# A change to a kernel

A Trainium2 kernel in Tile. Each change is traced through the code before it is run; then its result is given, and at the end why.

## The inputs

From the reference program:

~~~python
D_MODEL = 1024
BATCH = 1
SEQ = 512
DEPTH = 2
N_A_LAYERS = DEPTH // 2
N_B_LAYERS = DEPTH - N_A_LAYERS
EPS = 1e-6
NEG_INF = -1e30
GDN_QK_HEADS = 8
GDN_V_HEADS = 16
GDN_HEAD_DIM = 128
GDN_QK_DIM = GDN_QK_HEADS * GDN_HEAD_DIM
GDN_V_DIM = GDN_V_HEADS * GDN_HEAD_DIM
GDN_CONV_DIM = 2 * GDN_QK_DIM + GDN_V_DIM
GDN_IN_DIM = GDN_CONV_DIM + GDN_V_DIM + 2 * GDN_V_HEADS
GDN_CONV_WIDTH = 4
GDN_CHUNK = 64
SWA_Q_HEADS = 16
SWA_KV_HEADS = 4
SWA_GROUP = SWA_Q_HEADS // SWA_KV_HEADS
SWA_HEAD_DIM = 64
SWA_WINDOW = 128
SWA_BLOCK = 128
REL_BUCKETS = 32
REL_MAX_DISTANCE = 128
D_FF = 2816
FFN_CONV_WIDTH = 3
kernel_name = 'hybrid_gdn_swa_yoco'
_drawn_inputs = setup_inputs
def setup_inputs(seed: int = 0) -> dict:
    key = jax.random.key(seed)
    ks = jax.random.split(key, 24)
    f32 = jnp.float32
    def nrm(k, shape, scale):
        return jax.random.normal(k, shape, f32) * scale
    def gain(k, shape):
        return 1.0 + 0.02 * jax.random.normal(k, shape, f32)
    dt = jnp.exp(jax.random.uniform(ks[5], (N_A_LAYERS, GDN_V_HEADS), f32,
                                    minval=math.log(1e-3), maxval=math.log(1e-1)))
    return {
        'x': nrm(ks[0], (BATCH, SEQ, D_MODEL), 1.0),
        'a_norm_w': gain(ks[1], (N_A_LAYERS, D_MODEL)),
        'a_w_in': nrm(ks[2], (N_A_LAYERS, D_MODEL, GDN_IN_DIM), D_MODEL ** -0.5),
        'a_conv_w': nrm(ks[3], (N_A_LAYERS, GDN_CONV_WIDTH, GDN_CONV_DIM), GDN_CONV_WIDTH ** -0.5),
        'a_a_log': jnp.log(jax.random.uniform(ks[4], (N_A_LAYERS, GDN_V_HEADS), f32,
                                              minval=1.0, maxval=16.0)),
        'a_dt_bias': dt + jnp.log(-jnp.expm1(-dt)),
        'a_out_norm_w': gain(ks[6], (N_A_LAYERS, GDN_HEAD_DIM)),
        'a_w_out': nrm(ks[7], (N_A_LAYERS, GDN_V_DIM, D_MODEL), GDN_V_DIM ** -0.5),
        'kv_norm_w': gain(ks[8], (D_MODEL,)),
        'w_kv': nrm(ks[9], (D_MODEL, 2 * SWA_KV_HEADS * SWA_HEAD_DIM), D_MODEL ** -0.5),
        'b_norm_w': gain(ks[10], (N_B_LAYERS, D_MODEL)),
        'b_w_q': nrm(ks[11], (N_B_LAYERS, D_MODEL, SWA_Q_HEADS * SWA_HEAD_DIM), D_MODEL ** -0.5),
        'b_sinks': nrm(ks[12], (N_B_LAYERS, SWA_Q_HEADS), 0.5),
        'b_w_o': nrm(ks[13], (N_B_LAYERS, SWA_Q_HEADS * SWA_HEAD_DIM, D_MODEL),
                     (SWA_Q_HEADS * SWA_HEAD_DIM) ** -0.5),
        'rel_bias_table': nrm(ks[14], (REL_BUCKETS, SWA_Q_HEADS), 0.5),
        'ffn_norm_w': gain(ks[15], (DEPTH, D_MODEL)),
        'ffn_w_up': nrm(ks[16], (DEPTH, D_MODEL, 2 * D_FF), D_MODEL ** -0.5),
        'ffn_conv_w': nrm(ks[17], (DEPTH, FFN_CONV_WIDTH, 2 * D_FF), FFN_CONV_WIDTH ** -0.5),
        'ffn_conv_b': nrm(ks[18], (DEPTH, 2 * D_FF), 0.02),
        'ffn_w_down': nrm(ks[19], (DEPTH, D_FF, D_MODEL), D_FF ** -0.5),
        'final_norm_w': gain(ks[20], (D_MODEL,)),
    }
def setup_inputs(seed=0):
    import zlib
    import numpy as np
    out = dict(_drawn_inputs(seed))
    spreads = {}
    factors = {'a_out_norm_w': 4.357,
     'kv_norm_w': 8.0,
     'b_norm_w': 8.0,
     'b_sinks': 64.0,
     'ffn_norm_w': 2.879,
     'ffn_conv_b': 3.022,
     'final_norm_w': 8.722}
    for name, (base, spread) in spreads.items():
        noise = np.random.default_rng([zlib.crc32(name.encode()), seed]).standard_normal(out[name].shape)
        drawn = base * np.exp(spread * noise) if base else spread * noise
        out[name] = jnp.asarray(drawn.astype(out[name].dtype))
    for name, factor in factors.items():
        out[name] = (out[name] * factor).astype(out[name].dtype)
    return out
~~~

## The kernel

This version passes the check below. Parts that the changes do not touch are left out, as marked.

~~~python
from contextlib import ExitStack
import concourse.bass as bass
import concourse.tile as tile
from concourse import mybir
from concourse.masks import make_identity
from concourse._compat import with_exitstack
F32 = mybir.dt.float32
F32R = mybir.dt.float32r
BF16 = mybir.dt.bfloat16
AF = mybir.ActivationFunctionType
ALU = mybir.AluOpType
AX = mybir.AxisListType
PSUM = bass.MemoryType.PSUM
DRAM = bass.MemoryType.DRAM
P = 128
T = 512
NC = T // P
D = 1024
KD = D // P
EPS = 1e-6
NEG = -1e30
HQK = 8
HV = 16
DFF = 2816
NF = DFF // P
ORDER = [
# ... lines 27 to 32 left out
SHIFT = {"R": 6, "B": -28, "g": -40, "K": -1, "N": 7, "C": -2, "P": -3}
# ... lines 34 to 60 left out
):
    nc = tc.nc
    V, S, G, PE, SP = nc.vector, nc.scalar, nc.gpsimd, nc.tensor, nc.sync
    cp = ctx.enter_context(tc.tile_pool(name="const", bufs=1))
    cp.tile([P, 40], F32, name="gap_x")
    dp = ctx.enter_context(tc.tile_pool(name="scratch", bufs=1, space=DRAM))
    cnt = [0]
    def nm(s):
        cnt[0] += 1
        return f"{s}_{cnt[0]}"
    wpool = ctx.enter_context(tc.tile_pool(name="weights", bufs=1, side="right"))
    psum = ctx.enter_context(tc.tile_pool(name="ps", bufs=1, space=PSUM))
    BANKS = {"d": 3, "g": 2, "s": 2, "p": 1}
    main = ctx.enter_context(tc.tile_pool(name="main", bufs=1))
    PAIRS = {"sy": 4, "nt": 2, "kT": 2, "qT": 2, "at": 2, "ktok": 2, "vt": 2, "pz": 2, "m32": 1}
    ROWS = {
        "xh": 8,
        "xl": 8,
        "acc": 2,
        "sz": 2,
        "va": 2,
        "dt": 4,
        "ol": 1,
        "zl": 1,
# ... lines 85 to 88 left out
        "p6s": 1,
        "gr": 1,
        "f": 3,
    }
    def row(tag, dt=F32, n=T):
        return main.tile([P, n], dt, tag=tag, bufs=ROWS[tag], name=nm(tag))
    def pair(tag, dt=F32):
        return main.tile([P, 2, T], dt, tag=tag, bufs=PAIRS[tag], name=nm(tag))
    def bank(tag):
        return psum.tile([P, T], F32, tag=tag, bufs=BANKS[tag], name=nm(tag))
    def const(shape, dt=F32, s="c"):
        return cp.tile(list(shape), dt, name=nm(s))
    def load_stage(w, r0, kt, c0):
        st = wpool.tile([P, 8, 256], F32, tag="stage", bufs=2, name=nm("stage"))
        SP.dma_start(st[:, :kt, :], tiles_of(w, r0, kt, c0))
        return st
    def tiles_of(w, r0, kt, c0):
        return w[r0 : r0 + kt * P, c0 : c0 + 256].rearrange("(k p) c -> p k c", p=P)
    def cast(st, kt, half, m=P):
        hi = wpool.tile([P, 8, P], F32R, tag="whi", bufs=3, name=nm("whi"))
        lo = wpool.tile([P, 8, P], F32R, tag="wlo", bufs=3, name=nm("wlo"))
        src = st[:, :kt, half * P : half * P + m]
        S.copy(hi[:, :kt, :m], src)
        V.tensor_tensor(lo[:, :kt, :m], src, hi[:, :kt, :m].bitcast(F32), op=ALU.subtract)
        return hi, lo
    def load_rows(w, tags):
        rows = [row(t)[:].rearrange("p (k c) -> p k c", k=2) for t in tags]
        for i, r in enumerate(rows):
            SP.dma_start(r, tiles_of(w, 2 * i * P, 2, 0))
        return rows
    def cast_rows(rows, half):
        w = weights()
        for i, r in enumerate(rows):
            cast_to(w, 2 * i, r[:, :, half * P : half * P + P])
        return w
    def weights():
        return [wpool.tile([P, 8, P], F32R, tag=t, bufs=3, name=nm(t)) for t in ("whi", "wlo")]
    def cast_to(w, at, src):
        n = src.shape[1]
        hi, lo = [t[:, at : at + n, :] for t in w]
        S.copy(hi, src)
        V.tensor_tensor(lo, src, hi.bitcast(F32), op=ALU.subtract)
    def mm3(ps, w, kt, xh, xl, first=True, last=True, m=P):
        hi, lo = w
        done = []
        for k in range(kt):
            PE.matmul(ps, hi[:, k, :m], xh[k], start=first and k == 0, stop=False)
            PE.matmul(ps, hi[:, k, :m], xl[k][:], start=False, stop=False)
            done.append(PE.matmul(ps, lo[:, k, :m], xh[k], start=False, stop=last and k == kt - 1))
        return done
    def split(src, hi, lo):
        S.copy(hi[:], src)
        V.tensor_tensor(lo[:], src, hi[:].bitcast(F32), op=ALU.subtract)
    def split_scaled(src, col, hi, lo):
        S.activation(hi[:], src, AF.Identity, scale=col)
        V.scalar_tensor_tensor(lo[:], src, col, hi[:].bitcast(F32), op0=ALU.mult, op1=ALU.subtract)
    def behind(later, earlier):
        info = mybir.DependencyInfo(mybir.DependencyClass.NoSync, mybir.DependencyReason.DATA)
        tc.add_manual_dep(later.ins, earlier.ins.name, info, reason="order of issue")
    def together(makes, *after):
        first = None
        for make in makes:
            if first is None:
                first = make()
                for a in after:
                    behind(first, a)
            else:
                with tc.high_priority(JUMP):
                    behind(make(), first)
    JUMP = 4000000
    def turn_row(ps, src, *after):
        cut = [slice(c * P, (c + 1) * P) for c in range(NC)]
        together([lambda cs=cs: PE.transpose(ps[:, cs], src[:, cs], ident[:]) for cs in cut], *after)
    xs = []
    for c in range(NC):
        xt = main.tile([P, D], F32, tag="sy", bufs=4, name=nm("xt"))
        SP.dma_start(xt[:], x[0, c * P : (c + 1) * P, :])
        xs.append(xt)
    win = a_w_in[0]
    first = wpool.tile([P, 8, 256], F32, tag="stage", bufs=2, name=nm("stage"))
    for i in range(2):
        cs = slice(HQK * P + i * P, HQK * P + (i + 1) * P)
        SP.dma_start(first[:, :, i * P : (i + 1) * P], win[:, cs].rearrange("(k p) c -> p k c", p=P))
    held_stage = {HQK * P: first}
    ident = const([P, P], s="ident")
    make_identity(nc, ident[:])
    identr = const([P, P], F32R, s="identr")
    S.copy(identr[:], ident[:])
    ones = const([P, P], s="ones")
    V.memset(ones[:], 1.0)
    epsc = const([P, 1], s="eps")
    V.memset(epsc[:], EPS)
    onec = ones[:, 0:1]
    warm = const([P, 1], s="warm")
    S.activation(warm[:], epsc[:], AF.Sqrt)
    def columns(parts, n, s, q=SP, tag="acc", place="g"):
        st = row(tag, n=P)
        r = 0
        for ap in parts:
            k = ap.shape[0]
            q.dma_start(st[r : r + k, :], ap)
            r += k
        ps = bank(place)
        PE.transpose(ps[:, :n], st[:n, :], ident[:n, :n])
        t = const([P, n], s=s)
        V.tensor_copy(t[:], ps[:, :n])
        return t
# ... lines 196 to 207 left out
    NA, NFFN, NKV, NB, CB = 0, 8, 24, 32, 40
    for c in range(NC):
        junk = main.tile([P, D], F32, tag="nt", bufs=2, name=nm("junk"))
        r = const([P, 1], s="rx")
        S.activation(junk[:], xs[c], AF.Square, accum_out=r[:])
        S.activation(r[:], r[:], AF.Sqrt, bias=epsc[:, 0:1], scale=1.0 / D)
        V.reciprocal(r[:], r[:])
        V.tensor_scalar(xs[c][:], xs[c][:], r[:, 0:1], None, op0=ALU.mult)
    xh, xl = [], []
    for k in range(KD):
        ps = bank("g") if k % 2 else bank("s")
        for c in range(NC):
            PE.transpose(ps[:, c * P : (c + 1) * P], xs[c][:, k * P : (k + 1) * P], ident[:])
        h, l = row("xh", F32R), row("xl", F32R)
        split_scaled(ps[:], norm_c[:, NA + k : NA + k + 1], h, l)
# ... lines 223 to 225 left out
    def conv_silu(ps, t, o):
        acc = row("acc")
        S.activation(acc[:], ps[:], AF.Identity, scale=cw_c[:, 96 + t : 97 + t])
        for d in range(1, 4):
            col = cw_c[:, 32 * (3 - d) + t : 32 * (3 - d) + t + 1]
            V.scalar_tensor_tensor(acc[:, d:], ps[:, : T - d], col, acc[:, d:], op0=ALU.mult, op1=ALU.add)
        S.activation(o, acc[:], AF.Silu)
        return o
    st = [{} for _ in range(4)]
    passes = {}
    def project(c0, i):
        if c0 not in held_stage:
            held_stage[c0] = load_stage(win, 0, 8, c0)
        ps = bank("d")
        passes[c0 + P * i] = mm3(ps[:], cast(held_stage[c0], 8, i), KD, xh, xl)
        return ps
    def key_proj(g, i):
        if i == 0:
            st[g]["k"] = pair("kT")
        conv_silu(project(HQK * P + 256 * g, i), 8 + 2 * g + i, st[g]["k"][:, i, :])
    key_proj(0, 0)
    wpool.tile([P, 120], F32, tag="gap", bufs=1, name="gap_w")
    QKV = 2 * HQK * P + HV * P
    gst = wpool.tile([P, 8, 256], F32, tag="stage", bufs=2, name=nm("gst"))
# ... lines 250 to 252 left out
    S.dma_start(gst[:, :, 32:48], win[:, c_b + 16 : c_b + 32].rearrange("(k p) c -> p k c", p=P))
    gw = cast(gst, KD, 0, m=48)
    gps = bank("d")
    mm3(gps[:48, :], gw, KD, xh, xl, m=48)
    gp16 = const([48, 2], s="gp16")
    SP.dma_start(gp16[32:48, 0:1], a_a_log.rearrange("a h -> h a"))
    SP.dma_start(gp16[32:48, 1:2], a_dt_bias.rearrange("a h -> h a"))
    nega = const([48, 1], s="nega")
    S.activation(nega[32:48, :], gp16[32:48, 0:1], AF.Exp)
    V.tensor_scalar(nega[32:48, :], nega[32:48, :], -1.0, None, op0=ALU.mult)
    R = row("sz")
    G.memset(R[0:80, :], 0.0)
    dtb = gp16[32:48, 1:2]
    sp_a = row("va")
    S.activation(R[0:16, :], gps[0:16, :], AF.Sigmoid)
    S.activation(sp_a[32:48, :], gps[32:48, :], AF.Abs, bias=dtb)
    S.activation(sp_a[32:48, :], sp_a[32:48, :], AF.Exp, scale=-1.0)
    S.activation(sp_a[32:48, :], sp_a[32:48, :], AF.Ln, bias=ones[32:48, 0:1])
    sp_r = row("va")
    S.activation(sp_r[32:48, :], gps[32:48, :], AF.Relu, bias=dtb)
    V.tensor_tensor(sp_a[32:48, :], sp_a[32:48, :], sp_r[32:48, :], op=ALU.add)
    V.tensor_scalar(sp_r[32:48, :], sp_a[32:48, :], nega[32:48, 0:1], None, op0=ALU.mult)
    for c in range(NC):
        cs = slice(c * P, (c + 1) * P)
        V.tensor_tensor_scan(R[32:48, cs], ones[32:48, 0:P], sp_r[32:48, cs], 0.0, op0=ALU.mult, op1=ALU.add)
    for c in range(NC):
        cs = slice(c * P, (c + 1) * P)
        V.tensor_scalar(
            R[64:80, cs], R[32:48, cs], -1.0, R[32:48, c * P + P - 1 : c * P + P], op0=ALU.mult, op1=ALU.add
        )
    gr = row("gr", F32R)[:, :]
    G.memset(gr.bitcast(F32), 0.0)
    S.copy(gr[0:16, :], R[32:48, :])
    ghi2 = row("sz", F32R)
    S.copy(ghi2[32:48, :], R[32:48, :])
    V.tensor_tensor(gr[32:48, :], R[32:48, :], ghi2[32:48, :].bitcast(F32), op=ALU.subtract)
    sk = const([P, 16], s="sk")
    G.memset(sk[:], 0.0)
    G.affine_select(sk[:], sk[:], pattern=[[-1, 16]], compare_op=ALU.not_equal, fill=1.0, base=0, channel_multiplier=1)
    G.affine_select(sk[:], sk[:], pattern=[[-1, 16]], compare_op=ALU.not_equal, fill=1.0, base=-32, channel_multiplier=1)
    skr = const([P, 16], F32R, s="skr")
    S.copy(skr[:], sk[:])
    mneg = row("acc", n=P)
    G.memset(mneg[:], 0.0)
    G.affine_select(
        mneg[:],
        mneg[:],
        pattern=[[1, P]],
        compare_op=ALU.is_ge,
        fill=-(2.0**100),
        base=0,
        channel_multiplier=-1,
    )
    mnegr = const([P, P], F32R, s="mnegr")
    S.copy(mnegr[:], mneg[:])
    gtp = bank("g")
    turned_gates = [
        PE.transpose(gtp[:, c * 80 : c * 80 + 80], R[0:80, c * P : (c + 1) * P], ident[0:80, 0:80])
        for c in range(NC)
    ]
    gt = const([P, NC, 80], s="gt")
    S.copy(gt[:], gtp[:, 0 : NC * 80].rearrange("p (c r) -> p c r", c=NC))
    def hc(ap):
        return ap.rearrange("p c h -> p h c")
    beta_t, gc_t, gd_t = hc(gt[:, :, 0:16]), hc(gt[:, :, 32:48]), hc(gt[:, :, 64:80])
    ngc = const([P, 16, NC], s="ngc")
    V.tensor_scalar(ngc[:], gc_t, -1.0, None, op0=ALU.mult)
    egc = const([P, 16, NC], s="egc")
    S.activation(egc[:], gc_t, AF.Exp)
    negegc = const([P, 16, NC], s="negegc")
    V.tensor_scalar(negegc[:], egc[:], -1.0, None, op0=ALU.mult)
    egd = const([P, 16, NC], s="egd")
    S.activation(egd[:], gd_t, AF.Exp)
    gl16 = const([P, 16, NC], s="gl16")
    V.tensor_tensor(gl16[:], gc_t, gd_t, op=ALU.add)
    egl = const([P, 16, NC], s="egl")
    S.activation(egl[:], gl16[:], AF.Exp)
    Xg = main.tile([P, 4, T], F32, tag="Xg", bufs=1, name="Xg")
    G.memset(Xg[:], 0.0)
    pz = [pair("pz")[:, 0, 0:256] for _ in range(2)]
    tmp6 = row("p6s")
    sso = const([P, 16, NC], s="sso")
    f_c = const([P, 16, NC], s="fc")
    sse = const([P, 2, 8, NC], s="sse")
    nk = const([P, 8, NC], s="nk")
    rk2 = const([P, 8, NC], s="rk2")
    brk = const([P, 16, NC], s="brk")
    kap = const([P, 16, NC], s="kap")
    nd = dp.tile([4, 4, NC, 4, 32, 32], F32, name="nd")
    td = dp.tile([4, 4, NC, 4, 32, 32], F32, name="td")
    od = dp.tile([4, P, NC, T], F32, name="od")
    zd = dp.tile([HV, P, T], F32, name="zd")
    yd = dp.tile([HV, P, T], F32, name="yd")
# ... lines 346 to 358 left out
    def key_norms(g):
        pr = slice(2 * g, 2 * g + 2)
        st[g]["kk"] = pair("m32")
        for i in range(2):
            kT = st[g]["k"][:, i, :]
            ps = bank("g")
            cut = [slice(c * P, (c + 1) * P) for c in range(NC)]
            together([lambda cs=cs: PE.matmul(ps[:, cs], kT[:, cs], kT[:, cs], start=True, stop=True) for cs in cut])
            S.copy(st[g]["kk"][:, i, :], ps[:])
            diag = row("va")
            d3 = diag[:].rearrange("p (c t) -> p c t", c=NC)
            V.tensor_tensor(
                d3,
                ps[:].rearrange("p (c t) -> p c t", c=NC),
                ident[:].unsqueeze(1).to_broadcast([P, NC, P]),
                op=ALU.mult,
            )
            V.tensor_reduce(sse[:, 0, 2 * g + i, :], d3, axis=AX.X, op=ALU.add)
        V.tensor_scalar(sse[:, 0, pr, :], sse[:, 0, pr, :], EPS, None, op0=ALU.add)
        V.reciprocal(rk2[:, pr, :], sse[:, 0, pr, :])
        S.activation(nk[:, pr, :], sse[:, 0, pr, :], AF.Sqrt)
        for i in range(2):
            hs = slice(4 * g + 2 * i, 4 * g + 2 * i + 2)
            V.tensor_tensor(
                brk[:, hs, :],
                beta_t[:, hs, :],
                rk2[:, 2 * g + i : 2 * g + i + 1, :].to_broadcast([P, 2, NC]),
                op=ALU.mult,
            )
            V.tensor_tensor(kap[:, hs, :], brk[:, hs, :], egd[:, hs, :], op=ALU.mult)
    def key_products(g, i):
        st[g]["nt", i] = pair("nt")
        for j in range(2):
            hh = 2 * i + j
            h = 4 * g + hh
            ps = bank("g")
            PE.matmul(ps[:], skr[:, h : h + 1].to_broadcast([P, P]), gr, start=True, stop=False)
            PE.matmul(
                ps[:].rearrange("p (c t) -> p c t", c=NC),
                identr[:],
                mnegr[:].unsqueeze(1).to_broadcast([P, NC, P]),
                start=False,
                stop=True,
            )
            dt = row("dt")
            for c in range(NC):
                cs = slice(c * P, (c + 1) * P)
                S.activation(dt[:, cs], ps[:, cs], AF.Exp, bias=ngc[:, h, c : c + 1])
            d3 = dt[:].rearrange("p (c t) -> p c t", c=NC)
            V.tensor_tensor(d3, d3, brk[:, h, :].unsqueeze(2).to_broadcast([P, NC, P]), op=ALU.mult)
            nt = st[g]["nt", i][:, j, :]
            V.tensor_tensor(nt, st[g]["kk"][:, i, :], dt[:], op=ALU.mult)
            for b in range(4):
                bs = slice(32 * b, 32 * b + 32)
                SP.dma_start(
                    nd[g, hh, :, b, :, :].rearrange("n s c -> s n c"),
                    nt[bs, :].rearrange("p (n c) -> p n c", n=NC)[:, :, bs],
                )
            st[g]["dt", hh] = dt
    def query_proj(g, i):
        if i == 0:
            st[g]["q"] = pair("qT")
        conv_silu(project(256 * g, i), 2 * g + i, st[g]["q"][:, i, :])
    def query_norms(g):
        for i in range(2):
            ps = bank("g")
            junk = row("va")
            turn_row(ps, st[g]["q"][:, i, :])
            for c in range(NC):
                cs = slice(c * P, (c + 1) * P)
                S.activation(junk[:, cs], ps[:, cs], AF.Square, accum_out=sse[:, 1, 2 * g + i, c : c + 1])
        pr = slice(2 * g, 2 * g + 2)
        V.tensor_scalar(sse[:, 1, pr, :], sse[:, 1, pr, :], EPS, None, op0=ALU.add)
    def query_products(g, i):
        pq = bank("g")
        k, q = st[g]["k"][:, i, :], st[g]["q"][:, i, :]
        cut = [slice(c * P, (c + 1) * P) for c in range(NC)]
        together([lambda cs=cs: PE.matmul(pq[:, cs], k[:, cs], q[:, cs], start=True, stop=True) for cs in cut])
        at = pair("at")
        for j in range(2):
            V.tensor_tensor(at[:, j, :], pq[:], st[g]["dt", 2 * i + j][:], op=ALU.mult)
            st[g]["at", 2 * i + j] = at[:, j, :]
    def key_tokens(g, i):
        ps = bank("g")
        turn_row(ps, st[g]["k"][:, i, :])
        kt = pair("ktok")
        for j in range(2):
            V.tensor_tensor(
                kt[:, j, :].rearrange("p (c t) -> p c t", c=NC),
                ps[:].rearrange("p (c t) -> p c t", c=NC),
                kap[:, 4 * g + 2 * i + j, :].unsqueeze(2).to_broadcast([P, NC, P]),
                op=ALU.mult,
            )
            st[g]["kt", 2 * i + j] = kt[:, j, :]
    def value_proj(g, hh):
        i, j = hh // 2, hh % 2
        v = row("va")
        conv_silu(project(2 * HQK * P + 512 * g + 256 * i, j), 16 + 4 * g + hh, v[:])
        if j == 0:
            st[g]["vt", i] = pair("vt")
        ps = bank("g")
        turn_row(ps, v)
        vt = st[g]["vt", i][:, j, :]
        for c in range(NC):
            cs = slice(c * P, (c + 1) * P)
            S.activation(vt[:, cs], ps[:, cs], AF.Copy, scale=nk[:, 2 * g + i, c : c + 1])
        st[g]["v", hh] = vt
    def solve(g, part):
        if part == 0:
            N = main.tile([64, 32, 32], F32, tag="sy", bufs=4, name=nm("sN"))
            Tm = main.tile([64, 32, 32], F32, tag="sy", bufs=4, name=nm("sT"))
# ... lines 470 to 474 left out
        N, Tm = st[g]["N"], st[g]["T"]
        for s in range(8 * part, min(8 * part + 8, 31)):
            n, m = 31 - s, s + 1
            tv = tmp6[0:64, : n * m].rearrange("p (a b) -> p a b", a=n)
            V.tensor_tensor(
                tv,
                N[:, s, s + 1 : 32].unsqueeze(2).to_broadcast([64, n, m]),
                Tm[:, s : s + 1, 0:m].to_broadcast([64, n, m]),
                op=ALU.mult,
            )
# ... lines 485 to 494 left out
    def levels(g, pr):
        Yt = pair("sy")
        X = Xg[:, 2 * pr : 2 * pr + 2, :]
# ... lines 498 to 503 left out
        for c in range(8):
            ks = slice(32 * c, 32 * c + 32)
            PE.matmul(p1[32:64, ks], n4[0:32, c, 32:64], x4[0:32, c, 0:32], start=True, stop=True)
            PE.matmul(p1[96:128, ks], n4[64:96, c, 96:128], x4[64:96, c, 64:96], start=True, stop=True)
        S.copy(z[32:64, :], p1[32:64, 0:256])
        S.copy(z[96:128, :], p1[96:128, 0:256])
        p3 = bank("s")
        for c in range(8):
            ks = slice(32 * c, 32 * c + 32)
            PE.matmul(p3[32:64, ks], y4[32:64, c, 32:64], z[32:64, ks], start=True, stop=True)
            PE.matmul(p3[64:96, ks], z[96:128, ks], y4[96:128, c, 96:128], start=True, stop=True)
            PE.matmul(p3[0:32, ks], z[32:64, ks], y4[32:64, c, 32:64], start=True, stop=True)
        blocks = lambda ps, r: ps[r : r + 32, 0:256].rearrange("p (n j) -> p n j", n=8)
        V.tensor_scalar(x4[32:64, :, 0:32], blocks(p3, 32), -1.0, None, op0=ALU.mult)
        V.tensor_scalar(y4[0:32, :, 32:64], blocks(p3, 0), -1.0, None, op0=ALU.mult)
        V.tensor_scalar(y4[64:96, :, 96:128], blocks(p3, 64), -1.0, None, op0=ALU.mult)
        half = lambda c: slice(64, 128) if c % 2 == 0 else slice(0, 64)
        other = lambda c: half(c + 1)
        w64 = lambda c: slice(64 * (c // 2), 64 * (c // 2) + 64)
        p6 = bank("p")
        for c in range(8):
            PE.matmul(p6[half(c), w64(c)], n4[0:64, c, 64:128], x4[0:64, c, 0:64], start=True, stop=True)
        p6s = tmp6
        for c in range(2):
            S.copy(p6s[64:128, 256 * c : 256 * c + 256], p6[half(c), 0:256])
        p7 = bank("s")
        for c in range(8):
            k = 256 * (c % 2) + 64 * (c // 2)
            PE.matmul(p7[other(c), w64(c)], p6s[64:128, k : k + 64], y4[64:128, c, 64:128], start=True, stop=True)
        for c in range(2):
            yb = y4[0:64, c : 8 : 2, 64:128]
# ... lines 535 to 539 left out
    def scan(g, c):
        w = st[g]
        S0 = w.get("S")
        cs = slice(c * P, (c + 1) * P)
        hj = [(h, slice(h * P, (h + 1) * P)) for h in range(4)]
        last = []
# ... lines 546 to 616 left out
    def gate_proj(h):
        ps = project(QKV + 256 * (h // 2), h % 2)
        sz = row("sz")
        S.activation(sz[:], ps[:], AF.Silu)
        SP.dma_start(zd[h], sz[:])
# ... lines 622 to 639 left out
    rb = dp.tile([16, 384], F32, name="rb")
    sink = const([P, 16], s="sink")
    nsink = const([P, 16], s="nsink")
    def bias_rows():
        SP.dma_start(sink[:], b_sinks[0:1, :].to_broadcast([P, 16]))
        V.tensor_scalar(nsink[:], sink[:], -1.0, None, op0=ALU.mult)
        oh_t = row("gr")
        SP.dma_start(oh_t[0:32, 0:P], onehot)
        SP.dma_start(oh_t[0:32, P : P + 16], rel_bias_table)
        rp = bank("g")
        PE.matmul(rp[0:16, 0:P], oh_t[0:32, P : P + 16], oh_t[0:32, 0:P], start=True, stop=True)
        rv = row("zl")
        V.memset(rv[0:16, 0:384], NEG)
        V.tensor_copy(rv[0:16, P - 1 : 2 * P - 1], rp[0:16, 0:P])
        SP.dma_start(rb[:], rv[0:16, 0:384])
    JOBS = {
# ... lines 656 to 669 left out
    base = tc.cur_priority
# ... lines 671 to 687 left out
    ROLES = {
# ... lines 689 to 702 left out
    YROLE = ["kT", "qT", "nt", "nt", "sy", "sy", "kT", "qT", "sy", "sy", "at", "at", "ktok", "ktok", "vt", "vt"]
    turn = {}
    def nxt(role, tags):
        turn[role] = turn.get(role, -1) + 1
        return tags[turn[role] % len(tags)]
    def r2(role, dt=F32):
        return row(nxt(role, ROLES[role]), dt)
    def wide(role):
        return pair(nxt("wide", YROLE), F32R)
    def third_stage():
        return main.tile([P, 6, 256], F32, tag="st3", bufs=1, name=nm("st3"))
# ... lines 714 to 725 left out
    h4 = main.tile([P, 4, T], F32, tag="Xg", bufs=1, name="h4")
# ... lines 727 to 733 left out
    xrows += [row("f")[:] for _ in range(2)]
    for m in range(KD):
        x3 = xrows[m].rearrange("p (c e) -> p c e", c=NC)
        SP.dma_start(x3, x[0, :, m * P : (m + 1) * P].rearrange("(c p) e -> p c e", p=P))
        pt = bank("g")
        turn_row(pt, xrows[m])
        S.copy(hT[m], pt[:])
    for m2 in range(KD // 2):
        sts = [load_stage(a_w_out[0], 1024 * u, 8, 256 * m2) for u in range(2)]
        for j in range(2):
            m = 2 * m2 + j
            ps = bank("d")
            for u in range(2):
# ... lines 747 to 749 left out
    def rstd_cols(h):
        acc = None
        for k in range(KD):
            sq = r2("sum" if acc is None else "hsq")
            S.activation(sq[:], h[k], AF.Square)
            if acc is None:
                acc = sq
            else:
                V.tensor_tensor(acc[:], acc[:], sq[:], op=ALU.add)
        ps = bank("g")
        for c in range(NC):
            PE.matmul(ps[:, c : c + 1], acc[:, c * P : (c + 1) * P], onec, start=True, stop=True)
        rt = const([P, NC], s="rt")
        S.activation(rt[:], ps[:, 0:NC], AF.Sqrt, bias=epsc[:, 0:1], scale=1.0 / D)
        V.reciprocal(rt[:], rt[:])
        return rt
    def rstd_rows(h):
        rt = rstd_cols(h)
        dg = third_stage()[:, 0:2, :].rearrange("p k c -> p (k c)")
        V.tensor_tensor(
            dg[:].rearrange("p (c t) -> p c t", c=NC),
            ident[:].unsqueeze(1).to_broadcast([P, NC, P]),
            rt[:].unsqueeze(2).to_broadcast([P, NC, P]),
            op=ALU.mult,
        )
        ps = bank("g")
        PE.matmul(ps[:], ones[:], dg[:], start=True, stop=True)
        r = r2("rstd")
        S.copy(r[:], ps[:])
        return r
    def normed(h, off):
        xh, xl = [], []
        for k in range(KD):
            a, b = r2("xh", F32R), r2("xl", F32R)
            split_scaled(h[k], norm_c[:, off + k : off + k + 1], a, b)
            xh.append(a)
            xl.append(b)
        return xh, xl
    def ffn(l, h, last=False):
# ... lines 789 to 791 left out
        def tap(j, t):
            i = j * 2 * NF + t
            return fcw[l][:, i : i + 1] if i < 128 else onw_c[:, 4 * l + i - 128 : 4 * l + i - 127]
        def up(w, t, tag):
            ps = bank("d")
            mm3(ps[:], w, KD, uh, ul)
            u = r2("u")
            V.tensor_tensor(u[:], ps[:], rs[:], op=ALU.mult)
            acc = r2(tag)
            b = CB + 2 * NF * l + t
            S.activation(acc[:], u[:], AF.Identity, bias=norm_c[:, b : b + 1], scale=tap(2, t))
            for d in (1, 2):
                V.scalar_tensor_tensor(
                    acc[:, d:], u[:, : T - d], tap(2 - d, t), acc[:, d:], op0=ALU.mult, op1=ALU.add
                )
            return acc
        for t0, t1 in ((0, 12), (12, NF)):
            plain = last and t1 == NF
# ... lines 810 to 815 left out
                sv = load_stage(wup, 0, 8, DFF + t * P)
                f = []
                for j in range(2):
                    a = up(cast(sg, 8, j), t + j, "ga")
                    S.activation(a[:], a[:], AF.Silu)
                    b = up(cast(sv, 8, j), NF + t + j, "va")
                    V.tensor_tensor(b[:], a[:], b[:], op=ALU.mult)
                    f.append(b)
                sevens.append(forms(*f, rows, plain))
            n = len(sevens)
            parts = (range(0, 3), range(3, n))
            todo = []
            for m2 in range(KD // 2):
                srcs = [tiles_of(wdn, (t0 + 2 * r[0]) * P, 2 * len(r), 256 * m2) for r in parts]
                sts = [down_stage(src) for src in srcs]
                if not (plain and m2 == KD // 2 - 1):
                    todo.append(seven_products(sts, srcs, parts, sevens, h_pairs[m2], m2 % 2))
                    if m2 == 1:
                        advance(todo, "0 1 0")
                    elif m2 > 1:
                        advance(todo, f"{m2 - 2} {m2 - 1} {m2} ")
                    if m2 == KD // 2 - 1:
                        advance(todo, f"{m2 - 1} {m2} {m2}")
                    continue
                advance(todo, f"{m2 - 2} {m2 - 1} {m2 - 1}")
                xs2 = [x for f in sevens for x in (f["f0"], f["f1"])]
                def last_mm(ps, ws, ts, u):
                    r = parts[u]
                    for i, k in enumerate(range(2 * r[0], 2 * r[-1] + 2)):
                        (hi, lo), (xhi, xlo) = ws[u], xs2[k]
                        PE.matmul(ps, hi[:, i, :], xhi[:, ts], start=k == 0, stop=False)
                        PE.matmul(ps, hi[:, i, :], xlo[:, ts], start=False, stop=False)
                        PE.matmul(ps, lo[:, i, :], xhi[:, ts], start=False, stop=k == 2 * n - 1)
                ws = [cast(sts[u], 2 * len(parts[u]), 0) for u in range(2)]
                ps = bank("d")
                for u in range(2):
                    last_mm(ps[:], ws, slice(0, T), u)
                V.tensor_tensor(h[KD - 2], h[KD - 2], ps[:], op=ALU.add)
                ws = [cast(sts[u], 2 * len(parts[u]), 1) for u in range(2)]
                final(h, lambda ps, ts, u: last_mm(ps, ws, ts, u))
    HALF = [slice(0, 256), slice(256, 512)]
    def form_rows():
        for _ in range(len(YROLE)):
            w = wide("G")
            yield w[:, 0, :]
            yield w[:, 1, :]
        for tag in ("S", "S", "us", "f", "f", "f", "gr"):
            yield row(tag, F32R)[:]
        w = pair("m32", F32R)
        yield w[:, 0, :]
        yield w[:, 1, :]
        yield row("acc", F32R)[:]
    def forms(f0, f1, rows, plain):
        B11, B12, B21, B22 = f0[:, HALF[0]], f0[:, HALF[1]], f1[:, HALF[0]], f1[:, HALF[1]]
# ... lines 870 to 873 left out
        V.tensor_tensor(tb[:, HALF[1]], B21, ta[:, HALF[1]], op=ALU.subtract)
        def parts(src, hi, lo):
            S.copy(hi, src)
            V.tensor_tensor(lo, src, hi.bitcast(F32), op=ALU.subtract)
            return hi, lo
        def halves(names, w):
            return {n: [t[:, HALF[i]] for t in w] for i, n in enumerate(names)}
        w1 = parts(f1[:], next(rows), next(rows))
        out = {"f1": w1, **halves(("B21", "B22"), w1)}
        if plain:
            out["f0"] = parts(f0[:], next(rows), next(rows))
            out.update(halves(("B11",), out["f0"]))
        else:
            r = next(rows)
            out["B11"] = parts(B11, r[:, HALF[0]], r[:, HALF[1]])
        out.update(halves(("T1", "T2"), parts(ta[:], next(rows), next(rows))))
        out.update(halves(("T3", "T4"), parts(tb[:], next(rows), next(rows))))
        return out
    def advance(todo, order):
        for i in order.split():
            next(todo[int(i)])
    turns = [0]
    def down_stage(src):
        kt = src.shape[1]
        turns[0] += 1
        if turns[0] % 3 == 0:
            st = third_stage()
        else:
            st = wpool.tile([P, 8, 256], F32, tag="stage", bufs=2, name=nm("stage"))
        SP.dma_start(st[:, :kt, :], src)
        return st
    def seven_products(sts, srcs, parts, sevens, hp, odd):
        h11, h12, h21, h22 = [hp[:, i, HALF[u]] for i in range(2) for u in range(2)]
        n = len(sevens)
        def blocks(u):
            e, o = slice(0, 2 * len(parts[u]), 2), slice(1, 2 * len(parts[u]), 2)
            return sts[u][:, e, 0:P], sts[u][:, o, 0:P], sts[u][:, e, P : 2 * P], sts[u][:, o, P : 2 * P]
        def product(ps, w, at, form, u, first=True, step=2):
            for i, k in enumerate(parts[u]):
                hi, lo = sevens[k][form]
                wk = at + step * i
                kw = dict(skip_group_check=not first)
                PE.matmul(ps, w[0][:, wk, :], hi, start=first and k == 0, stop=False, **kw)
                PE.matmul(ps, w[0][:, wk, :], lo, start=False, stop=False, **kw)
                PE.matmul(ps, w[1][:, wk, :], hi, start=False, stop=k == n - 1, **kw)
        def add(dst, ps):
            V.tensor_tensor(dst, dst, ps, op=ALU.add)
        a, b, d, c = [bank(t)[:, 0:256] for t in ("d", "g", "s", "d" if odd else "p")]
        for u in range(2):
            A11, A12, A21, A22 = blocks(u)
            nk, end = len(parts[u]), u == 1
            V.tensor_tensor(A21, A21, A22, op=ALU.add)
            w = cast(sts[u], 2 * nk, 0)
            product(a, w, 0, "B11", u)
            if end:
                add(h11, a)
            product(b, w, 1, "B21", u)
            if end:
                add(h11, b)
            V.tensor_tensor(A11, A21, A11, op=ALU.subtract)
            V.tensor_tensor(A12, A12, A11, op=ALU.subtract)
            w = cast(sts[u], 2 * nk, 1)
            product(d, w, 0, "T1", u)
            if end:
                add(h22, d)
            product(c, w, 1, "T4", u)
            if end:
                add(h21, c)
            V.tensor_tensor(A22, A22, A11, op=ALU.subtract)
            yield
        e = bank("g")[:, 0:256]
        w4 = weights()
        for u in range(2):
            w = cast(sts[u], 2 * len(parts[u]), 0)
            product(a, w, 0, "T2", u, first=False)
            product(d, w, 1, "B22", u, first=False)
            cast_to(w4, 4 * u, blocks(u)[3])
        add(hp.rearrange("p u (v t) -> p (u v) t", v=2)[:, 1:4, :], a.unsqueeze(1).to_broadcast([P, 3, 256]))
        add(h12, d)
        for u in range(2):
            product(e, w4, 4 * u, "T3", u, step=1)
        add(hp[:, 1, :].rearrange("p (u t) -> p u t", u=2), e.unsqueeze(1).to_broadcast([P, 2, 256]))
        yield
    def final(h, last_down):
        hw, acc = [], None
        for k in range(KD):
            t = r2("xh")
            hw.append(t)
            if k == KD - 1:
                break
            V.tensor_scalar(t[:], h[k], onw_c[:, 9 + k : 10 + k], None, op0=ALU.mult)
            sq = r2("sum" if acc is None else "hsq")
            S.activation(sq[:], h[k], AF.Square)
            if acc is None:
                acc = sq
            else:
                V.tensor_tensor(acc[:], acc[:], sq[:], op=ALU.add)
        def turned(hf, c, tag):
            pt = bank(tag)
            for k in range(4):
                PE.transpose(pt[:, k * P : (k + 1) * P], hw[4 * hf + k][:, c * P : (c + 1) * P], ident[:])
            return pt
        CUTS = [(0, 2), (2, 4)]
        parts = [bank("d") for _ in CUTS]
        S.activation(warm[:], acc[:, 0:1], AF.Sqrt)
        front = [turned(0, c, t) for c, t in enumerate(["s", "s", "p", "g"])]
        h7, w7 = h[KD - 1], hw[KD - 1]
        sq7 = r2("hsq")
        rt = const([P, NC], s="rt")
        ts = [slice(a * P, b * P) for a, b in CUTS]
        def finish(u):
            c0, c1 = CUTS[u]
            cs = slice(c0, c1)
            V.tensor_scalar(w7[:, ts[u]], h7[:, ts[u]], onw_c[:, 16:17], None, op0=ALU.mult)
            S.activation(sq7[:, ts[u]], h7[:, ts[u]], AF.Square)
            back = [turned(1, c, "s" if u and c % 2 else "d") for c in range(c0, c1)]
            ps = bank("g")
            for c in range(c0, c1):
                for x in (acc, sq7):
                    PE.matmul(ps[:, c : c + 1], x[:, c * P : (c + 1) * P], onec, start=x is acc, stop=x is sq7)
            S.activation(rt[:, cs], ps[:, cs], AF.Sqrt, bias=epsc[:, 0:1], scale=1.0 / D)
            V.reciprocal(rt[:, cs], rt[:, cs])
            for c in range(c0, c1):
                for hf, pt in enumerate((front[c], back[c - c0])):
                    y = r2("xl")
                    if hf:
                        S.activation(y[:], pt[:], AF.Copy, scale=rt[:, c : c + 1])
                    else:
                        V.tensor_scalar(y[:], pt[:], rt[:, c : c + 1], None, op0=ALU.mult)
                    SP.dma_start(out[0, c * P : (c + 1) * P, hf * T : (hf + 1) * T], y[:])
        n = len(CUTS)
# ... lines 1005 to 1012 left out
    Vp = main.tile([P, NC, 256], F32, tag="m32", bufs=1, name="Vp")
    def attention(h):
# ... lines 1015 to 1018 left out
        for kv in range(2):
# ... lines 1020 to 1022 left out
            for i in range(2):
                ps = bank("d")
                mm3(ps[:], cast(st, 8, i) if kv else cast_rows(key_weights, i), KD, kxh, kxl)
                products.append(ps)
            if kv == 0:
                rs = rstd_rows(h)
            for i, ps in enumerate(products):
                f = r2("va")
                V.tensor_tensor(f[:], ps[:], rs[:], op=ALU.mult)
                if kv == 0:
                    near, far = keys[i]
                    split(f[:], near[:, 0, :], near[:, 1, :])
                    for a, b in ((slice(0, 64), slice(64, 128)), (slice(64, 128), slice(0, 64))):
                        SP.dma_start(far[a, :, :].bitcast(F32), near[b, :, :].bitcast(F32))
                else:
                    pt = bank("g")
                    for c in range(NC):
                        cs = slice(c * P, (c + 1) * P)
                        turned_values.append(PE.transpose(pt[:, cs], f[:, cs], ident[:]))
                    S.copy(Vp[:, :, i * P : (i + 1) * P], pt[:].rearrange("p (c e) -> p c e", c=NC))
        qxh, qxl = normed(h, NB)
        S.activation(warm[:], rs[:, 0:1], AF.Exp, scale=0.0)
        stq = {}
        bias, queries, heads = {}, {}, {}
        ah, al = [], []
        issued = []
        def one_by_one(ps, w, k, xh, xl, first, last):
            hi, lo = w
            issued.append(PE.matmul(ps, hi[:, k, :], xh, start=first, stop=False))
            yield
            PE.matmul(ps, hi[:, k, :], xl, start=False, stop=False)
            yield
            PE.matmul(ps, lo[:, k, :], xh, start=False, stop=last)
            yield
# ... lines 1057 to 1073 left out
        def scores(u):
# ... lines 1075 to 1078 left out
            sm = cp.tile([P, 12], F32, tag="sm", bufs=4, name=nm("sm"))
# ... lines 1080 to 1118 left out
        def turn_back(u):
            for i in range(2):
                e, kb0, W = heads[u, i]
                pt = bank("g")
                for b in range(2 * W // P):
                    PE.transpose(pt[:, b * P : (b + 1) * P], e[:, b * P : (b + 1) * P], ident[:])
                pT = r2("pT")
                S.copy(pT[:, 0 : 2 * W], pt[:, 0 : 2 * W])
                heads[u, i] = (pT, kb0, W)
# ... lines 1128 to 1153 left out
        def out_tile(m, sts={}):
            if m % 2 == 0:
                sts[m // 2] = load_stage(b_w_o[0], 0, 8, 128 * m)
            return bank("d"), cast(sts[m // 2], 8, m % 2)
        begun = 5
        def early_outputs(opened):
            for m in range(3):
                opened.append(out_tile(m))
                ps, w = opened[m]
                for k in range(begun):
                    yield from one_by_one(ps[:], w, k, ah[k], al[k], k == 0, False)
        def late_outputs(opened, ks):
            for k in ks:
                for ps, w in opened:
                    yield from one_by_one(ps[:], w, k, ah[k], al[k], False, False)
        at, opened = [], []
        def dense():
            for p in range(2, 8):
                yield from query(p)
            yield from early_outputs(opened)
        def take(stream, n):
            for _ in range(n):
                next(stream, None)
# ... lines 1177 to 1214 left out
_INS = [
# ... lines 1216 to 1237 left out
_OUTS = [((1, T, D), "float32")]
_STARTS = list(range(16)) + [16, 19, 21, 24, 27, 31, 35, 40, 46, 52, 59, 67, 77, 87, 99, 113, 128]
def kernel(**inputs):
# ... lines 1241 to 1251 left out
    for name in _INS + ["onehot"]:
        a = onehot if name == "onehot" else _np.ascontiguousarray(inputs[name])
        arrays[f"in_{name}_dram"] = a
        args.append(nc.dram_tensor(f"in_{name}_dram", a.shape, _mybir.dt.from_np(a.dtype), kind="ExternalInput").ap())
    for i, (shape, dtype) in enumerate(_OUTS):
        dt = _mybir.dt.from_np(_np.dtype(dtype))
        args.append(nc.dram_tensor(f"out_{i}_dram", shape, dt, kind="ExternalOutput").ap())
# ... lines 1259 to 1263 left out
~~~

## The check

Each version is built for the chip and then run in the instruction-level simulator with its race detector on. The run must end, and the outputs must be finite and agree with the reference within bounds. A version can fail by a data race, a semaphore race, a deadlock, NaN or inf, wrong values, a read of memory that it has not written, or a refusal by the build. The simulator fills memory that was never written with NaN and refuses most reads of bytes that still belong to an earlier tile. Tile gives a tile its slot at its first write; tiles of one tag take their slots in the order in which the code first writes them, while other ready work may be reordered; a deadlock over slots is found when the kernel is built.

## Change 1, to the kernel above

~~~diff
--- before.py
+++ after.py
@@ -172,8 +172,6 @@
     held_stage = {HQK * P: first}
     ident = const([P, P], s="ident")
     make_identity(nc, ident[:])
-    identr = const([P, P], F32R, s="identr")
-    S.copy(identr[:], ident[:])
     ones = const([P, P], s="ones")
     V.memset(ones[:], 1.0)
     epsc = const([P, 1], s="eps")
@@ -292,19 +290,6 @@
     G.affine_select(sk[:], sk[:], pattern=[[-1, 16]], compare_op=ALU.not_equal, fill=1.0, base=-32, channel_multiplier=1)
     skr = const([P, 16], F32R, s="skr")
     S.copy(skr[:], sk[:])
-    mneg = row("acc", n=P)
-    G.memset(mneg[:], 0.0)
-    G.affine_select(
-        mneg[:],
-        mneg[:],
-        pattern=[[1, P]],
-        compare_op=ALU.is_ge,
-        fill=-(2.0**100),
-        base=0,
-        channel_multiplier=-1,
-    )
-    mnegr = const([P, P], F32R, s="mnegr")
-    S.copy(mnegr[:], mneg[:])
     gtp = bank("g")
     turned_gates = [
         PE.transpose(gtp[:, c * 80 : c * 80 + 80], R[0:80, c * P : (c + 1) * P], ident[0:80, 0:80])
@@ -315,8 +300,6 @@
     def hc(ap):
         return ap.rearrange("p c h -> p h c")
     beta_t, gc_t, gd_t = hc(gt[:, :, 0:16]), hc(gt[:, :, 32:48]), hc(gt[:, :, 64:80])
-    ngc = const([P, 16, NC], s="ngc")
-    V.tensor_scalar(ngc[:], gc_t, -1.0, None, op0=ALU.mult)
     egc = const([P, 16, NC], s="egc")
     S.activation(egc[:], gc_t, AF.Exp)
     negegc = const([P, 16, NC], s="negegc")
@@ -392,18 +375,12 @@
             hh = 2 * i + j
             h = 4 * g + hh
             ps = bank("g")
-            PE.matmul(ps[:], skr[:, h : h + 1].to_broadcast([P, P]), gr, start=True, stop=False)
-            PE.matmul(
-                ps[:].rearrange("p (c t) -> p c t", c=NC),
-                identr[:],
-                mnegr[:].unsqueeze(1).to_broadcast([P, NC, P]),
-                start=False,
-                stop=True,
-            )
+            PE.matmul(ps[:], skr[:, h : h + 1].to_broadcast([P, P]), gr, start=True, stop=True)
             dt = row("dt")
             for c in range(NC):
                 cs = slice(c * P, (c + 1) * P)
-                S.activation(dt[:, cs], ps[:, cs], AF.Exp, bias=ngc[:, h, c : c + 1])
+                S.activation(dt[:, cs], ps[:, cs], AF.Relu, bias=gc_t[:, h, c : c + 1], scale=-1.0)
+            S.activation(dt[:], dt[:], AF.Exp, scale=-1.0)
             d3 = dt[:].rearrange("p (c t) -> p c t", c=NC)
             V.tensor_tensor(d3, d3, brk[:, h, :].unsqueeze(2).to_broadcast([P, NC, P]), op=ALU.mult)
             nt = st[g]["nt", i][:, j, :]
@@ -437,6 +414,10 @@
         at = pair("at")
         for j in range(2):
             V.tensor_tensor(at[:, j, :], pq[:], st[g]["dt", 2 * i + j][:], op=ALU.mult)
+            a3 = at[:, j, :].rearrange("p (c t) -> p c t", c=NC)
+            G.affine_select(
+                a3, a3, pattern=[[0, NC], [1, P]], compare_op=ALU.is_ge, fill=0.0, base=0, channel_multiplier=-1
+            )
             st[g]["at", 2 * i + j] = at[:, j, :]
     def key_tokens(g, i):
         ps = bank("g")
@@ -831,13 +812,12 @@
                 if not (plain and m2 == KD // 2 - 1):
                     todo.append(seven_products(sts, srcs, parts, sevens, h_pairs[m2], m2 % 2))
                     if m2 == 1:
-                        advance(todo, "0 1 0")
+                        for i in (0, 1, 0, 0, 1, 1):
+                            next(todo[i])
                     elif m2 > 1:
-                        advance(todo, f"{m2 - 2} {m2 - 1} {m2} ")
-                    if m2 == KD // 2 - 1:
-                        advance(todo, f"{m2 - 1} {m2} {m2}")
+                        for _ in range(3):
+                            next(todo[m2])
                     continue
-                advance(todo, f"{m2 - 2} {m2 - 1} {m2 - 1}")
                 xs2 = [x for f in sevens for x in (f["f0"], f["f1"])]
                 def last_mm(ps, ws, ts, u):
                     r = parts[u]
@@ -889,9 +869,6 @@
         out.update(halves(("T1", "T2"), parts(ta[:], next(rows), next(rows))))
         out.update(halves(("T3", "T4"), parts(tb[:], next(rows), next(rows))))
         return out
-    def advance(todo, order):
-        for i in order.split():
-            next(todo[int(i)])
     turns = [0]
     def down_stage(src):
         kt = src.shape[1]
@@ -941,7 +918,7 @@
                 add(h21, c)
             V.tensor_tensor(A22, A22, A11, op=ALU.subtract)
             yield
-        e = bank("g")[:, 0:256]
+        e = bank("p" if odd else "g")[:, 0:256]
         w4 = weights()
         for u in range(2):
             w = cast(sts[u], 2 * len(parts[u]), 0)
~~~

### Trace

1. The diff, hunk by hunk.
 - H1 drops `identr` (const, F32R) and its `S.copy`.
 - H2 drops `mneg` (a `row("acc")`), its two G instructions, `mnegr` and its copy.
 - H3 drops `ngc` and its V instruction.
 - H4, `key_products`: one matmul into the `g` bank with `stop=True`, then four Relu activations with bias `gc_t` and scale -1, then one Exp over `dt` with scale -1.
 - H5, `query_products`: adds an in-place `G.affine_select` on `at[:, j, :]`.
 - H6 and H7, `ffn`: new order of generator steps, and `advance` is removed.
 - H8, `seven_products`: `e` takes tag `p` when `odd`, else `g`.

2. Names removed. Printed uses of `identr` and `mnegr` are the matmul that H4 removes. The printed use of `ngc` is the old Exp bias. `advance` was called in three places and all three are gone. Parts of `scan`, `values` and others are left out, so their use of these names cannot be read. The const pool shrinks and no space sum is needed. `mneg` was one first write in tag `acc`, and its removal only relaxes that tag.

3. The matmul in H4. `skr[:, h]` is 1 at partitions h and 32+h. `gr` holds the rounded gate sum in rows 0:16, its remainder in 32:48, and zeros elsewhere from the `G.memset`. The output is therefore gc(t) on all 128 partitions. It is one matmul of 512 fp32 columns, which is one bank, with `start=True`, so the whole output is overwritten. No second matmul needs an open group. This closes.

4. What does `dt` hold now? For partition s and column t, the Relu gives max(gc(s) - gc(t), 0), and the Exp with scale -1 gives exp(-that). `nega` is negative and the softplus is not, so gc falls with t inside a chunk. For t >= s the result is exp(gc(t) - gc(s)), the old value. For t < s the argument would be positive, but -ps + gc(s) is not positive, so the Relu gives 0 and the Exp gives 1. No overflow is possible. The old code gave 0 there, so `dt` lost its mask, and every reader has to be followed.

5. Is the bias operand legal? `gc_t` is `gt[:, :, 32:48]` rearranged to [P, 16, NC], so `gc_t[:, h, c : c + 1]` is [P, 1] fp32 in SBUF. `gt` was written by `S.copy` from the transposed gates, before any `key_products`. The second activation works in place on SBUF with the same access pattern. It reads what four ScalarE instructions wrote, and Tile draws those dependencies.

6. Reader one is `nt = kk * dt`. Its t < s entries were 0 and are now kk*brk, finite. `nd` receives the four 32x32 diagonal blocks, rows s, columns c. `solve` reads `N[:, s, s + 1 : 32]`: at s=0 columns 1..31, at s=15 columns 16..31, at s=30 column 31. All are strictly above the diagonal. `levels` reads `n4[0:32, c, 32:64]`, `n4[64:96, c, 96:128]` and `n4[0:64, c, 64:128]`, where every column exceeds every row. Thus no printed compute reader touches t < s. Lines 470-474, 485-494 and 498-503 are left out.

7. Reader two is `at = pq * dt`, which needs t < s to be zero. The new select has pattern [[0, NC], [1, P]], base 0 and channel_multiplier -1, so the value is t - s. It keeps where t - s >= 0 and fills 0.0 otherwise. At s=0 nothing is filled, at s=64 columns 0..63 of each chunk, at s=127 columns 0..126. The diagonal is kept, as the old `mneg` select with the same form kept it. The step 0 over NC repeats the mask in each chunk. The view [P, NC, P] matches two pattern dims.

8. Is that instruction legal and ordered? The operand is `at`, an SBUF fp32 pair. GpSimd cannot touch PSUM, by the Trainium skill's PSUM page, and `pq` is not its operand. V writes, then G reads and writes, then the reader of `st[g]["at", ...]` follows: cross-engine dependencies on one tile, which Tile tracks. Each Q7 core works on its own partitions in place. The slot of `at` (2 bufs) is only held longer. Readers of `dt` inside `scan` cannot be seen.

9. The generators. Each has three yields. With four tiles of m2, m2=0 runs nothing; m2=1 runs 0,1,0,0,1,1, so three steps each; m2=2 and m2=3 run three on themselves. No `next` goes beyond the third yield. In the plain part m2=3 is not appended, and 0, 1, 2 are complete by then. All sums into `h_pairs` are complete in the code before the final `last_mm`.

10. Do the stages deadlock? Loads cycle stage, stage, st3. In the first part, tile 0 takes loads 1 and 2 (stage), and tile 1 takes 3 (st3) and 4 (stage). Load 4 waits for load 1's last read, which is `cast_to(w4, 0, ...)` in step three of tile 0. Tile 1's first step needs load 3 only; its second step, which needs load 4, comes after both remaining steps of tile 0. Load 4 sits on SP behind 1 to 3, so it blocks nothing that tile 0 needs. The second part begins at load 9: st3, stage, stage, st3. The fourth again waits on the first. Beginning at 17: stage, st3, stage, stage, the same. This closes.

11. Do the PSUM slots deadlock?
 - Tile 0 step one: d1, g1, s1, p1. Tile 1 step one: d2, g2, s2, d3. This uses all 3 + 2 + 2 + 1 banks.
 - Tile 0 step two ends `b` at `add(h11, b)` and `c` at `add(h21, c)`, freeing g1 and p1.
 - Step three takes `e` in g, slot g1, free. Then `a` and `d` are freed.
 - Tile 1 step two ends g2 and d3; step three takes `e` in p, freed by tile 0.
 - Tile 2 takes d, g, s, p after that and `e` in g; tile 3 takes d, g, s, d, then `e` in p.
 No allocation waits on a later release.

12. Weight slots, 3 of each. In step three the first writes are w, then w4, then w again, with w4 held to the end: two live at once, three available. Tile 1's casts between tile 0's steps are read by matmuls issued straight after them. No weight tile is held across a yield.

13. Accumulation across steps. `a` gets B11 with start at k=0, then T2 with `first=False`. The PSUM page says that a start clears the bits only in its own bank. Tile 1's starts are in other banks (d2, d3), and `a` and `d` keep theirs until their last add. Tag `p` for `e` is a whole bank of its own, opened with start at k=0. Values hold.

14. Forecast: no printed fault. The riskiest access is the unmasked `dt`. It is closed for `at` by the new `affine_select` and for `nt` by `N[:, s, s + 1 : 32]` and the upper-block slices in `levels`. What remains is a left-out reader of `dt`, `nt`, `ngc` or `identr`. The version should pass.

Verdict before the run: it passes the check (chance of passing: 88 in 100).

### Result

The version passed the check.

## Why change 1 passed

A near version produced NaN or inf:

~~~text
NonfiniteError: dt.float32@g_112_477_set+128:[[512, 128], [1, 128]]_acted has 554 nonfinite elements, 3.38134765625%
~~~

From that version to this one:

~~~diff
--- before.py
+++ after.py
@@ -301,6 +301,4 @@
         return ap.rearrange("p c h -> p h c")
     beta_t, gc_t, gd_t = hc(gt[:, :, 0:16]), hc(gt[:, :, 32:48]), hc(gt[:, :, 64:80])
-    ngc = const([P, 16, NC], s="ngc")
-    V.tensor_scalar(ngc[:], gc_t, -1.0, None, op0=ALU.mult)
     egc = const([P, 16, NC], s="egc")
     S.activation(egc[:], gc_t, AF.Exp)
@@ -382,9 +380,8 @@
             for c in range(NC):
                 cs = slice(c * P, (c + 1) * P)
-                S.activation(dt[:, cs], ps[:, cs], AF.Exp, bias=ngc[:, h, c : c + 1])
+                S.activation(dt[:, cs], ps[:, cs], AF.Relu, bias=gc_t[:, h, c : c + 1], scale=-1.0)
+            S.activation(dt[:], dt[:], AF.Exp, scale=-1.0)
             d3 = dt[:].rearrange("p (c t) -> p c t", c=NC)
-            V.scalar_tensor_tensor(
-                d3, d3, 1.0, brk[:, h, :].unsqueeze(2).to_broadcast([P, NC, P]), op0=ALU.min, op1=ALU.mult
-            )
+            V.tensor_tensor(d3, d3, brk[:, h, :].unsqueeze(2).to_broadcast([P, NC, P]), op=ALU.mult)
             nt = st[g]["nt", i][:, j, :]
             V.tensor_tensor(nt, st[g]["kk"][:, i, :], dt[:], op=ALU.mult)
~~~

After `key_products` loses the `mnegr` matmul, nothing masks entries with t < s, where gc(t) - gc(s) is positive. The version stays finite because `AF.Relu` with `bias=gc_t[:, h, c : c + 1], scale=-1.0` gives max(gc(s) - gc(t), 0). The next `AF.Exp` with `scale=-1.0` therefore never exceeds 1.

In the near version, `S.activation(dt[:, cs], ps[:, cs], AF.Exp, bias=ngc[:, h, c : c + 1])` took the exponential first, and only then did the VectorE `ALU.min` with 1.0 cap it. The message names a `g` bank, not `dt`: `g_112` is a name that `bank("g")` gives, and the view is 128 partitions by 128 columns starting at column 128, marked `_acted`. That fits `ps[:, cs]` of chunk c = 1 after the activation function, with 554 nonfinite elements, so the overflow is in the Exp output, before the cap. The deciding rule comes from the code and the message: a later minimum does not undo an infinite intermediate for this check. In the original kernel the -(2.0**100) added by `mnegr` drove those arguments far negative.

The unmasked entries are now 1, not 0. `G.affine_select` zeroes them in `at`, and the printed compute readers of `nt`, such as `N[:, s, s + 1 : 32]`, take only columns above the diagonal. The reordered `ffn` steps also fit three `d`, two `g`, two `s` and one `p` bank.

On a chip. No chip run of this version is shown, and a pass in the simulator leaves that open.

The trace in hindsight. The forecast was right. Step 4 decided it: Relu before Exp, so "No overflow is possible". Steps 6 and 7 followed the lost mask to its printed readers. One count is false, in step 2: "`advance` was called in three places". The diff removes four calls: for m2 == 1, for m2 > 1, for m2 == KD // 2 - 1, and after `continue`. All four are gone, so nothing depends on the slip. Step 6 left unseen readers of `nt` open and step 8 left readers of `dt` in `scan` open; the pass settles for this simulator run that none gives a wrong value, and that no left-out line needs the removed names.

To carry over. When a mask added before an exponential is replaced by a clamp, check that the clamp bounds the argument before the Exp, and follow the entries that are no longer zero to every reader.
